# A change to a kernel

A Trainium2 kernel in raw Bass. Each change is traced through the code before it is run; then its result is given, and at the end why.

## The inputs

From the reference program:

~~~python
D_MODEL = 1024
BATCH = 1
SEQ = 512
DEPTH = 2
N_MIXERS = 2
HEAD_DIM = 64
N_HEADS = D_MODEL // HEAD_DIM
RWKV_DECAY_LORA = 64
RWKV_AAA_LORA = 64
RWKV_GATE_LORA = 128
RWKV_GN_EPS = 64e-5
MOBA_BLOCK = 256
MOBA_TOPK = 3
Q_CHUNK = 128
ROPE_THETA = 10000.0
MEM_TOKENS = 256
MEM_HEADS = 4
MEM_HEAD_DIM = D_MODEL // MEM_HEADS
MOE_GROUPS = 4
MOE_EXPERTS_PER_GROUP = 8
MOE_EXPERTS = MOE_GROUPS * MOE_EXPERTS_PER_GROUP
MOE_TOPK = 2
MOE_FF = D_MODEL // 2
MOE_ROW_BLOCK = 128
RMS_EPS = 1e-6
NEG_INF = -1e30
N_RWKV_LAYERS = (DEPTH + N_MIXERS - 1) // N_MIXERS
N_MOBA_LAYERS = DEPTH // N_MIXERS
kernel_name = "hybrid_rwkv7_moba_memxattn_hmoe"
F32 = jnp.float32
_drawn_inputs = setup_inputs
def setup_inputs(seed: int = 0) -> dict:
    key = jax.random.key(seed)
    ks = iter(jax.random.split(key, 40))
    D = D_MODEL
    def nrm(shape, scale):
        return jax.random.normal(next(ks), shape, F32) * scale
    def gain(shape):
        return 1.0 + nrm(shape, 0.05)
    NR, NM = N_RWKV_LAYERS, N_MOBA_LAYERS
    return {
        "x": nrm((BATCH, SEQ, D), 1.0),
        "mem": nrm((BATCH, MEM_TOKENS, D), 1.0),
        "positions": jnp.tile(jnp.arange(SEQ, dtype=jnp.int32)[None, :], (BATCH, 1)),
        "ln_mix": gain((DEPTH, D)),
        "ln_mem": gain((DEPTH, D)),
        "ln_memkv": gain((DEPTH, D)),
        "ln_ffn": gain((DEPTH, D)),
        "rw_mu": jax.random.uniform(next(ks), (NR, 6, D), F32),
        "rw_w0": nrm((NR, D), 0.5),
        "rw_w1": nrm((NR, D, RWKV_DECAY_LORA), D ** -0.5),
        "rw_w2": nrm((NR, RWKV_DECAY_LORA, D), 0.1 * RWKV_DECAY_LORA ** -0.5),
        "rw_a0": nrm((NR, D), 0.3),
        "rw_a1": nrm((NR, D, RWKV_AAA_LORA), D ** -0.5),
        "rw_a2": nrm((NR, RWKV_AAA_LORA, D), 0.1 * RWKV_AAA_LORA ** -0.5),
        "rw_g1": nrm((NR, D, RWKV_GATE_LORA), D ** -0.5),
        "rw_g2": nrm((NR, RWKV_GATE_LORA, D), RWKV_GATE_LORA ** -0.5),
        "rw_kk": 0.85 + nrm((NR, D), 0.05),
        "rw_ka": 1.0 + nrm((NR, D), 0.05),
        "rw_rk": nrm((NR, N_HEADS, HEAD_DIM), 0.3),
        "rw_wrkv": nrm((NR, 3, D, D), D ** -0.5),
        "rw_lnx_g": gain((NR, D)),
        "rw_lnx_b": nrm((NR, D), 0.01),
        "rw_wo": nrm((NR, D, D), D ** -0.5),
        "mb_wqkv": nrm((NM, D, 3 * D), D ** -0.5),
        "mb_wo": nrm((NM, D, D), D ** -0.5),
        "mx_wq": nrm((DEPTH, D, D), D ** -0.5),
        "mx_wkv": nrm((DEPTH, D, 2 * D), D ** -0.5),
        "mx_wo": nrm((DEPTH, D, D), D ** -0.5),
        "moe_wg": nrm((DEPTH, D, MOE_GROUPS), D ** -0.5),
        "moe_bg": nrm((DEPTH, MOE_GROUPS), 0.01),
        "moe_we": nrm((DEPTH, D, MOE_EXPERTS), D ** -0.5),
        "moe_be": nrm((DEPTH, MOE_EXPERTS), 0.01),
        "moe_w1": nrm((DEPTH, MOE_EXPERTS, D, MOE_FF), D ** -0.5),
        "moe_w3": nrm((DEPTH, MOE_EXPERTS, D, MOE_FF), D ** -0.5),
        "moe_w2": nrm((DEPTH, MOE_EXPERTS, MOE_FF, D), MOE_FF ** -0.5),
        "ln_f": gain((D,)),
    }
def setup_inputs(seed=0):
    import zlib
    import numpy as np
    out = dict(_drawn_inputs(seed))
    spreads = {}
    factors = {'ln_mem': 2.837, 'rw_w1': 3.755, 'rw_lnx_b': 2.853, 'moe_bg': 2.751, 'moe_be': 2.787}
    for name, (base, spread) in spreads.items():
        noise = np.random.default_rng([zlib.crc32(name.encode()), seed]).standard_normal(out[name].shape)
        drawn = base * np.exp(spread * noise) if base else spread * noise
        out[name] = __import__('jax').numpy.asarray(drawn.astype(out[name].dtype))
    for name, factor in factors.items():
        out[name] = (out[name] * factor).astype(out[name].dtype)
    return out
~~~

## The kernel

This version passes the check below. Parts that the changes do not touch are left out, as marked.

~~~python
import math
import concourse.bass as bass
import numpy as np
from concourse import mybir
from contextlib import ExitStack, nullcontext
F32 = mybir.dt.float32
F32R = mybir.dt.float32r
I32 = mybir.dt.int32
ALU = mybir.AluOpType
ACT = mybir.ActivationFunctionType
AX = mybir.AxisListType.X
P = 128
T, C, M = 512, 1024, 256
KT, TT, MT = C // P, T // P, M // P
L = 64
CH = T // L
PAIRS = KT
NH = C // L
HB = 512
# ... lines 20 to 47 left out
    both = lambda s: [(s, half, t) for half in range(2) for t in range(TT)]
# ... lines 49 to 78 left out
def attn_router_order(l):
    product = lambda m, *i: [("xattn_out", l, m, j) for j in i or (0, 1)]
    turned = lambda t: [("fn", l, t, half) for half in range(2)]
    route = lambda t: [("route", l, t)]
    return ([name for m in PRODUCTS[:-1] for name in product(m)] + product(3, 0) + turned(2) + product(3, 1) + turned(3)
            + route(2) + turned(0) + route(3) + turned(1) + route(0) + route(1))
def mix_order():
    turned = lambda t: [("mn", t, half) for half in range(2)]
    return turned(0) + [name for t in range(TT) for name in (turned(t + 1) if t + 1 < TT else []) + [("mq", 0, t)]]
def moba_order():
    scores = lambda p, q: [("ms", 2 * p + h, q) for h in range(2)] if p < PAIRS else []
    turned = lambda p, q: [("mp", 2 * p + h, q) for h in range(2)]
    values = lambda p: [("mo", p)] if p >= 0 else []
    spread = lambda p: [("eb", p)] if p >= 0 else []
    o = [name for q in range(TT) for name in scores(0, q)]
    for p in range(PAIRS):
# ... lines 95 to 115 stand in the diff
          mx_wkv, mx_wo, moe_wg, moe_bg, moe_we, moe_be, moe_w1, moe_w3, moe_w2, ln_f, out, stop=99):
    ctx = ExitStack()
    with ctx:
        def sb(name, shape, dt=F32):
            return ctx.enter_context(nc.sbuf_tensor(name, shape, dt))
        def sem(name):
            return ctx.enter_context(nc.semaphore(name))
# ... lines 123 to 131 left out
        XN = tiles(region(1), TT)
        HT = tiles(region(3), KT)
# ... lines 134 to 137 left out
        ident = sb("ident", [P, P])
        ones = sb("ones", [P, P])
        before = sb("before", [P, P])
# ... lines 141 to 152 left out
        bonus = sb("bonus", [P, PAIRS, CH])
# ... lines 154 to 177 left out
        ps = [ctx.enter_context(nc.psum_tensor(f"ps{i}", [P, HB], F32)) for i in range(8)]
# ... lines 179 to 200 left out
        pe_done = [sem(f"pe_done{g}") for g in range(2)]
        act_done = [sem(f"act_done{g}") for g in range(2)]
        dve_done = [sem(f"dve_done{g}") for g in range(2)]
# ... lines 204 to 235 left out
        def wait_filled(eng, name):
            eng.wait_ge(filled, WHERE[name] + 1)
        def wait_emptied(eng, name):
            g = WHERE[name]
            eng.wait_ge(emptied[g % 8], g // 8 + 1)
        def bank(name):
            return ps[WHERE[name] % 8]
# ... lines 243 to 248 left out
        GP = PAIRS // 2
        groups = []
        for g in range(2):
            views, end = {}, 0
            home = region(1 if g == 0 else 4, 2)
            for name, copies in ([("ar", 3), ("dec", 3)]
                                 + [(m, 2) for m in ("X", "Y", "Tm", "N", "K", "Bn", "bt", "kt")]
                                 + [(m, 1) for m in ("beta", "kappa", "gro", "rhs", "u", "S", "Yo")]):
                size = GP * L * (2 if name == "ar" else 1)
                made = []
                for _ in range(copies):
                    r = home[:, end:end + size]
                    end += size
                    made.append(r.rearrange("p (q s t) -> p q s t", q=GP, s=2) if name == "ar"
                                else r.rearrange("p (q t) -> p q t", q=GP))
                views[name] = made if copies > 1 else made[0]
            assert end <= 8192
            groups.append(views)
# ... lines 267 to 279 stand in the diff
            return by_chunk(r)[:, g * GP:(g + 1) * GP, c, :]
        qxT = tiles(R[0], KT)
        kxTs = [r[:, 0:2048].rearrange("p (k m) -> p k m", k=KT) for r in (RE, R[1])]
        xk0_w = [tiles(r, KT) for r in (R[3], region(3))]
        vx = R[1][:, 2048:4096].rearrange("p (m n) -> p m n", m=MT)
# ... lines 285 to 305 left out
        def tmp(*shape):
# ... lines 307 to 312 left out
            return r.rearrange(f"p ({' '.join(names)}) -> p {' '.join(names)}", **dict(zip(names, shape)))
# ... lines 314 to 327 left out
        def halves(w, last):
# ... lines 329 to 360 left out
        def unstacks(eng, copy, p, half):
            name = ("gn_t", p, half)
            wait_filled(eng, name)
            src = bank(name)[0:L, :].rearrange("p (c h t) -> p c h t", c=4, h=2)
            for hh in range(2):
                dst = HT[hh * L:(hh + 1) * L, p, half * 256:(half + 1) * 256].rearrange("p (c t) -> p c t", c=4)
# ... lines 367 to 381 left out
        def clear(eng, b):
            eng.memset(b["S"].rearrange("p q t -> p (q t)"), 0.0).then_inc(pre_done, 1)
# ... lines 384 to 390 left out
        def _(sp):
# ... lines 392 to 472 left out
                                 ).then_inc(lnx_loaded, 16)
            for g in range(2):
                wait_dve(sp, g, CH - 1, "kappa")
            load_mem(0)
            for half in range(2):
# ... lines 478 to 486 stand in the diff
            for l in range(2):
                if l == 1:
                    for _ in range(3):
                        load_pair(j)
                        j += 2
# ... lines 492 to 533 left out
        def _(pool):
# ... lines 535 to 544 left out
            triangle(ident[:], ident[:], ALU.not_equal, 1.0).then_inc(consts, 1)
# ... lines 546 to 574 left out
            for c in range(CH):
                for g in range(2):
                    wait_dve(pool, g, c, "beta")
# ... lines 578 to 586 left out
            for i in range(GS):
                pool.wait_ge(gn_scaled, i + 1)
                pool.tensor_tensor(sliced(r_all, i), sliced(r_all, i), sliced(ak_all, i), ALU.add).then_inc(gn_done, 1)
# ... lines 590 to 628 left out
        def _(act):
# ... lines 630 to 718 left out
            for half in range(2):
                for t in range(TT):
                    stack(v_all, ("v", half, t), half, t)
# ... lines 722 to 725 left out
            empties(A(hid_g, bank(("bonus",))[:], ACT.Copy), ("bonus",))
            for g in range(2):
                act.wait_ge(pre_done, 2)
                act.nop().then_inc(act_done[g], 1)
            A(gst[0:1, 0:1], ones[0:1, 0:1], ACT.Exp)
            half_bank = lambda g, i, h=0: (ps[4 * g + i][:, h * GP * L:(h + 1) * GP * L]
                                           .rearrange("p (q t) -> p q t", q=GP))
# ... lines 733 to 739 left out
            def mem_keys_out(l):
                for k in range(KT):
                    wait_filled(act, ("xk", l, k))
                    empties(A(kxTs[l][:, k], bank(("xk", l, k))[:, 0:M], ACT.Copy), ("xk", l, k))
            def exponentials(g, c):
                b = groups[g]
                if c == 0:
# ... lines 747 to 752 stand in the diff
            def crossed(dst, src, scale=1.0):
                for h in range(2):
                    to, at = slice(h * L, (h + 1) * L), slice((1 - h) * L, (2 - h) * L)
# ... lines 756 to 804 stand in the diff
                name = ("memT", 0, i)
                wait_filled(act, name)
                for h in range(2):
                    k = 2 * i + h
                    ins = A(memTs[0][:, k], bank(name)[:, h * M:(h + 1) * M], ACT.Copy, scale=col("ln_kv0", k))
                empties(ins, name)
            for i in range(GS):
                act.wait_ge(centred, i + 1)
                A(sliced(region(1), i), sliced(r_all, i), ACT.Square).then_inc(gn_sq, 1)
# ... lines 814 to 816 left out
            for p in range(PAIRS):
                for half in range(2):
                    if (2 * p + half) % 2 == 0:
                        unstacks(act, lambda o, i: A(o, i, ACT.Copy), p, half)
            for l in range(2):
                if l == 1:
# ... lines 823 to 826 left out
                    for t in range(TT):
# ... lines 828 to 830 left out
                        for k in range(4):
                            ins = A(HT[:, 4 + k, t * P:(t + 1) * P], bank(name)[:, k * P:(k + 1) * P], ACT.Copy,
                                    scale=col("ln_mix1", 4 + k))
                        empties(ins, name)
                    for s, dst in (("mk", km), ("mv", vm)):
                        for i in range(2):
                            name = (s, 1, i)
                            wait_filled(act, name)
                            A(dst[:, 2 + i, 0:HB], bank(name)[:], ACT.Copy)
                            empties(A(dst[:, i, 0:HB], bank(name)[:], ACT.Copy), name)
                    for p in range(KT):
                        wait_filled(act, ("mqT", p))
                        empties(A(qmT[:, p], bank(("mqT", p))[:], ACT.Copy), ("mqT", p))
# ... lines 844 to 915 left out
                for b in range(2):
                    A(hg[b].rearrange("p (a c) -> p a c", c=256), zero[0:BR].unsqueeze(1).to_broadcast([BR, C // 256, 256]),
                      ACT.Copy).then_inc(rows_cleared, 1)
# ... lines 919 to 924 left out
                def tanh(b, number):
                    act.wait_ge(up_done[l], number + 1)
                    A(th[b], ps[2 + b][:, 0:256], ACT.Tanh, scale=0.5).then_inc(th_done[l], 1)
                tanh(0, 0)
                for i, u, runs, _ in blocks(act, count):
                    b, number = u % 2, i * UNROLL + u
                    with runs(number):
                        act.wait_ge(hactT[l], number + 1)
                        A(hT[b], ps[4][:, 0:256], ACT.Copy).then_inc(hactT_out[l], 1)
                    with runs(number):
                        act.wait_ge(y_stored[l][b], i * (16 * UNROLL // 2) + (u // 2 * 16 + 16))
                        act.wait_ge(down_done[l], number + 1)
                        A(y[b], ps[5 + b][:], ACT.Copy).then_inc(y_out[l], 1)
# ... lines 938 to 941 left out
                A(gst[0:1, 0:1], ones[0:1, 0:1], ACT.Copy).then_inc(gathers_ended, 1)
# ... lines 943 to 946 left out
        def _(dve):
# ... lines 948 to 953 left out
            def norm_scale(norm):
# ... lines 955 to 958 left out
                for t in range(TT):
                    dst, src = XN[:, t], x[:, t]
                    if norm in NORM_FFN:
                        dst = dst.rearrange("p (k q) -> p k q", k=KT)
                        src = src.rearrange("p (q k) -> p k q", k=KT)
                    V.tensor_scalar(dst, src, rstd[:, t:t + 1], None, ALU.mult).then_inc(xn_ready, 1)
# ... lines 965 to 991 left out
            def t3(s):
# ... lines 993 to 996 left out
            def t2(s):
# ... lines 998 to 1002 left out
            def t4(s):
# ... lines 1004 to 1144 left out
            def decays():
                tmp = tiles(g_all, KT)
                for p in range(KT):
                    wait_emptied(dve, ("decay", p))
# ... lines 1149 to 1183 left out
            for p in range(KT):
# ... lines 1185 to 1194 left out
                V.scalar_tensor_tensor(tmp, tiles(r_all, KT)[:, p], col("rk", p), kraw, ALU.mult, ALU.mult
                                       ).then_inc(prod_ready, 1)
            wait_filled(dve, ("v", 1, TT - 1))
            clear(V, groups[1])
# ... lines 1199 to 1202 left out
            for even in range(2):
                for hh in range(2):
                    for t in range(TT):
                        last = V.tensor_copy(d[hh * 64:hh * 64 + 64, t, :, :, even], src[even * 64:even * 64 + 64, t, :, :, hh])
            empties(last, name)
# ... lines 1208 to 1214 stand in the diff
            def mem_scaled(l):
                dve.wait_ge(mem_loaded, 16 * (l + 1))
                if l == 0:
                    dve.wait_ge(mem_sq, MT)
                    V.tensor_scalar(mss[:], mss[:], 1.0 / C, RMS_EPS, ALU.mult, ALU.add).then_inc(mvar_ready, 1)
# ... lines 1220 to 1223 left out
            def prepare(g, c):
                b = groups[g]
                ar, dec = b["ar"][c % 3], b["dec"][c % 3]
                kk, ak, kc, rc = (chunk_of(r, g, c) for r in (kk_all, ak_all, k_all, r_all))
                wait_act(dve, g, c, "decay")
                V.tensor_tensor(ar[:, :, 0, 1:], kk[:, :, 1:], dec[:, :, :-1], ALU.mult).then_inc(dve_done[g], 1)
                V.tensor_copy(ar[:, :, 0, 0:1], kk[:, :, 0:1]).then_inc(dve_done[g], 1)
                V.tensor_tensor(ar[:, :, 1, :], rc, dec, ALU.mult).then_inc(dve_done[g], 1)
                wait_act(dve, g, c, "growth")
                if c:
                    wait_pe(dve, g, c - 1, "gram_k")
                V.tensor_tensor(b["beta"], ak, b["gro"], ALU.mult).then_inc(dve_done[g], 1)
                V.tensor_tensor(b["kappa"], kc, b["gro"], ALU.mult).then_inc(dve_done[g], 1)
            col_of = lambda g, s: ps[4 * g][:].rearrange("p (q s t) -> p q s t", q=GP, s=2)[:, :, s, :]
            def masked_b(g, c):
                b = groups[g]
                X, Tm, Bn = (b[m][c % 2] for m in ("X", "Tm", "Bn"))
                wait_pe(dve, g, c, "gram_b")
                V.tensor_tensor(X, col_of(g, 0), minus_strict, ALU.mult).then_inc(dve_done[g], 1)
                wait_dve(dve, g, c, "x0")
                V.tensor_tensor(Tm, X, unit, ALU.add).then_inc(dve_done[g], 1)
                V.tensor_tensor(Bn, col_of(g, 1), minus_incl, ALU.mult).then_inc(dve_done[g], 1)
            def masked_k(g, c):
                b = groups[g]
                wait_pe(dve, g, c, "gram_k")
                V.tensor_tensor(b["N"][c % 2], col_of(g, 0), strict, ALU.mult).then_inc(dve_done[g], 1)
                V.tensor_tensor(b["K"][c % 2], col_of(g, 1), incl, ALU.mult).then_inc(dve_done[g], 1)
# ... lines 1251 to 1290 stand in the diff
            per_row = lambda i: of(i).unsqueeze(2).to_broadcast([P, n_a, L])
            for i in range(GS):
                link(V.tensor_reduce(of(i), o(r_all, i), AX, ALU.add))
                link(V.tensor_scalar(of(i), of(i), 1.0 / L, None, ALU.mult))
                V.tensor_tensor(o(r_all, i), o(r_all, i), per_row(i), ALU.subtract).then_inc(centred, 1)
            dve.wait_ge(centred, GS)
            for i in range(GS):
                dve.wait_ge(gn_sq, i + 1)
                ins = V.tensor_reduce(of(i), o(region(1), i), AX, ALU.add)
# ... lines 1300 to 1303 left out
            dve.wait_ge(gates_done, 4 * CH)
            for i in range(GS):
                link(V.tensor_tensor(o(r_all, i), o(r_all, i), per_row(i), ALU.mult))
                V.tensor_tensor(sliced(r_all, i), sliced(r_all, i), sliced(g_all, i), ALU.mult).then_inc(gn_scaled, 1)
# ... lines 1308 to 1315 left out
            for l in range(2):
                if l == 1:
                    dve.wait_ge(sines_ready, 1)
                    u = [0]
                    def turn(dst, t, half, at):
                        at = at.rearrange("p (h j) -> p h j", j=32)
                        cs = cosn[:, t].unsqueeze(1).to_broadcast([P, 16, 32])
                        sn = sinn[:, t].unsqueeze(1).to_broadcast([P, 16, 32])
# ... lines 1324 to 1327 left out
                        A4, B4, D4 = (v.rearrange("p (h s) j -> p h s j", s=2) for v in
                                      (A_, B_, dst[:, t, half * HB:(half + 1) * HB].rearrange("p (h j) -> p h j", j=32)))
                        V.tensor_tensor(D4[:, :, 0], A4[:, :, 0], B4[:, :, 1], ALU.subtract)
                        V.tensor_tensor(D4[:, :, 1], A4[:, :, 1], B4[:, :, 0], ALU.add).then_inc(rotated, 1)
                    def turn_key(t, half):
                        steps = turn(km, t, half, km[:, t, half * HB:(half + 1) * HB])
# ... lines 1334 to 1336 left out
                    for half in range(2):
                        for t in range(TT):
                            name = ("mq", half, t)
                            wait_filled(dve, name)
                            steps = turn(qm, t, half, bank(name)[:])
# ... lines 1342 to 1633 left out
        def _(pe):
            nxt = [0]
            mm = nc.tensor.matmul
# ... lines 1637 to 1786 left out
            for t, scaled in enumerate(KSCALES):
                if t:
                    v_tile(1, t)
                for p in scaled:
                    finish(mm(start(("kscale", p))[:], lhsT=spread_sel[p // 2 * 32:p // 2 * 32 + 32, p % 2, :],
# ... lines 1792 to 1794 left out
            for v in range(2):
                for g in range(4):
                    ins = mm(d[32 * g:32 * g + 32, :], lhsT=pick[:, v, 0], rhs=tiles(region(1), KT)[:, 2 * g + v], start=v == 0,
# ... lines 1798 to 1801 left out
            for t in range(TT):
                ins = nc.tensor.transpose(d[:, t * P:(t + 1) * P], hid_g[:, t * P:(t + 1) * P], ident[:])
# ... lines 1804 to 1807 left out
            for g in range(2):
                pe.nop().then_inc(pe_done[g], 1)
            def each_head(dst, width, *terms):
                for q in range(GP):
                    for i, (lhs, rhs) in enumerate(terms):
                        for h in range(2):
                            r = slice(h * L, (h + 1) * L)
                            ins = mm(dst[r, q * width:(q + 1) * width], lhsT=lhs[r, q], rhs=rhs(r, q), start=i == 0,
                                     stop=i == len(terms) - 1)
                return ins
            of = lambda m: (lambda r, q: m[r, q])
            turn = lambda r, q: ident[r, r]
            def both_ways(across, own):
                (dst_a, lhs_a, rhs_a, width_a), (dst_o, lhs_o, rhs_o, width_o) = across, own
                for q in range(GP):
                    for h in range(2):
                        r, other = slice(h * L, (h + 1) * L), slice((1 - h) * L, (2 - h) * L)
                        a = mm(dst_a[other, q * width_a:(q + 1) * width_a], lhsT=lhs_a[r, q], rhs=rhs_a(r, q), start=True,
                               stop=True)
                        o = mm(dst_o[r, q * width_o:(q + 1) * width_o], lhsT=lhs_o[r, q], rhs=rhs_o(r, q), start=True,
# ... lines 1828 to 1898 stand in the diff
                    for i, (lhs, rhs) in enumerate(((rho, of(b["S"])), (K, v), (Bn, of(b["u"])))):
                        for h in range(2):
                            r, other = slice(h * L, (h + 1) * L), slice((1 - h) * L, (2 - h) * L)
                            o = mm(out_[other, cols], lhsT=lhs[r, q], rhs=rhs(r, q), start=i == 0, stop=i == 2)
                            if i < 2:
                                lhs_s, rhs_s = ((kt, v), (bt, of(b["u"])))[i]
                                s = mm(state[r, cols], lhsT=lhs_s[r, q], rhs=rhs_s(r, q), start=i == 0, stop=i == 1)
                s.then_inc(pe_done[g], 1)
                o.then_inc(pe_done[g], 1)
            for g in range(2):
# ... lines 1909 to 1940 stand in the diff
                    for s in range(2):
                        for m in range(MT):
                            pe.wait_ge(memn_ready, MT * l + m + 1)
                            k = 2 * i + s
                            ins = nc.tensor.transpose(d[:, s * M + m * P:s * M + (m + 1) * P],
# ... lines 1946 to 1953 stand in the diff
                    pe.wait_ge(xk0_loaded[j // 4], 16)
                d = start(("xk", 0, j))
                for k in range(KT):
                    if j == 0:
                        wait_emptied(pe, ("memT", 0, k // 2))
                    ins = mm(d[:, 0:M], lhsT=xk0_w[j // 4][:, k, (j % 4) * P:(j % 4 + 1) * P], rhs=memTs[0][:, k], start=k == 0,
                             stop=k == KT - 1)
                finish(ins)
            for p in range(PAIRS):
                pe.wait_ge(gn_done, p * GS // PAIRS + 1)
                for half in range(2):
                    d = start(("gn_t", p, half))
                    for c in range(4):
                        ins = nc.tensor.transpose(d[0:64, c * P:(c + 1) * P], by_chunk(r_all)[:, p, half * 4 + c, :],
                                                  ident[:])
# ... lines 1969 to 1973 left out
            for l in range(2):
                if l == 1:
                    def mix_turned(t, banks):
                        pe.wait_ge(xn_ready, 4 * 3 + t + 1)
                        for half in range(2):
                            for k in range(4):
                                c0 = (4 * half + k) * P
                                ins = nc.tensor.transpose(banks[half][:, k * P:(k + 1) * P], XN[:, t, c0:c0 + P], ident[:])
# ... lines 1982 to 1984 left out
                    for t in range(TT):
                        ahead = [start(("mn", t + 1, half)) for half in range(2)] if t + 1 < TT else None
# ... lines 1987 to 1989 left out
                        for k in range(KT):
                            if k == 5 and ahead:
# ... lines 1992 to 2111 left out
                def turned(t):
# ... lines 2113 to 2128 left out
                in_seven(("xattn_out", l), oxT, lambda k: wait_emptied(pe, ("xo", l, k // 2, k % 2)), lambda: turned(2))
# ... lines 2130 to 2159 left out
                def up(b, set_, number, turn, ks):
                    if 0 in ks:
                        pe.wait_ge(rowsT_out[l], number + 1)
                        pe.wait_ge(act_ready[l], number - 1 + PRE)
                        pe.wait_ge(e_w[l][3 * set_], turn * 16 + 16)
                        pe.wait_ge(e_w[l][3 * set_ + 1], turn * 16 + 16)
# ... lines 2166 to 2177 left out
                def down(b, set_, number, turn, hg_turn):
                    pe.wait_ge(hactT_out[l], number + 1)
                    pe.wait_ge(y_out[l], number - 1 + PRE)
                    pe.wait_ge(e_w[l][3 * set_ + 2], turn * 16 + 16)
# ... lines 2182 to 2206 left out
                for i, u, runs, past in blocks(pe, count):
                    b, number = u % 2, i * UNROLL + u
                    (set_, turn), (set_1, turn_1) = matrices(i, u, past), matrices(i, u + 1, past)
                    ahead = (1 - b, set_1, number + 1, turn_1)
# ... lines 2211 to 2235 left out
~~~

## The check

Each version is built for the chip and then run in the instruction-level simulator with its race detector on. The run must end, and the outputs must be finite and agree with the reference within bounds. A version can fail by a data race, a semaphore race, a deadlock, NaN or inf, wrong values, a read of memory that it has not written, or a refusal by the build. The simulator fills memory that was never written with NaN and refuses most reads of bytes that still belong to an earlier tile.

## Change 1, to the kernel above

~~~diff
--- before.py
+++ after.py
@@ -95,21 +95,23 @@
         for q in range(TT):
             o += scores(p + 1, q) + turned(p, q) + (spread(p - 1) if q == 0 else []) + (values(p - 1) if q == 1 else [])
     return o + spread(PAIRS - 1) + values(PAIRS - 1)
-def chunk_steps():
+def chunk_steps(g):
     pe, act, dve = [], [], []
-    of = lambda c, *steps: [(step, c) for step in steps if c < CH]
+    of = lambda c, *steps: [(step, c) for step in steps if 0 <= c < CH]
     prep = ("a_rest", "a_first", "rho", "beta", "kappa")
-    pe += of(0, "bt", "gram_b", "kt", "gram_k", "y0")
-    act += of(0, "decay", "growth") + of(1, "decay", "growth") + of(0, "bt", "kt", "y0")
-    dve += of(0, *prep, "x0", "t0", "bn", "n", "k") + of(1, *prep)
-    for c in range(CH):
-        ahead = lambda *steps: of(c + 1, *steps)
-        pe += ahead("bt", "gram_b") + of(c, "xy1") + ahead("kt", "gram_k") + of(c, "xy2", "t2", "xy3", "t3", "xy4")
-        pe += ahead("y0") + of(c, "t4", "y5", "t5", "rhs", "t6", "u", "s", "o")
-        act += of(c, "x1") + ahead("bt") + of(c, "x2") + ahead("kt") + of(c, "x3") + of(c + 2, "decay", "growth")
-        act += of(c, "x4") + ahead("y0") + of(c, "y5", "rhs", "u", "o")
-        dve += of(c, "y1") + ahead("x0", "t0", "bn") + of(c, "y2", "t2") + ahead("n", "k")
-        dve += of(c, "y3", "t3", "y4", "t4", "t5", "t6") + of(c + 2, *prep) + of(c, "s_add", "s")
+    pe += of(0, "turned", "gram_b", "y0", "gram_k")
+    act += of(0, "decay", "growth", "bt", "kt", "y0")
+    dve += of(0, *prep, "x0", "t0", "bn", "n", "k")
+    for c in range(CH + 1):
+        behind, ahead = (lambda *steps: of(c - 1, *steps)), (lambda *steps: of(c + 1, *steps))
+        pe += of(c, "xy1") + behind("rhs") + of(c, "xy2", "t2") + behind("u") + of(c, "xy3", "t3") + behind("s", "o")
+        pe += of(c, "xy4", "t4") + ahead("turned", "gram_b") + of(c, "y5", "t5") + ahead("y0", "gram_k") + of(c, "t6")
+        act += of(c, "x1") + (ahead("decay", "growth") + behind("rhs") if g == 0 else behind("rhs") + ahead("decay", "growth"))
+        act += of(c, "x2") + behind("u") + of(c, "x3")
+        act += behind("o") + of(c, "x4") + ahead("bt") + of(c, "y5") + ahead("kt", "y0")
+        dve += of(c, "y1") + (ahead(*prep) + of(c, "y2", "t2") if g == 0 else of(c, "y2", "t2") + ahead(*prep))
+        dve += of(c, "y3", "t3") + behind("s_add", "s") + of(c, "y4", "t4")
+        dve += ahead("x0", "t0", "bn") + of(c, "t5") + ahead("n", "k") + of(c, "t6")
     return [{step: i + 2 for i, step in enumerate(steps)} for steps in (pe, act, dve)]
 def trunk(nc, x_in, mem, positions, ln_mix, ln_mem, ln_memkv, ln_ffn, rw_mu, rw_w0, rw_w1, rw_w2, rw_a0, rw_a1,
           rw_a2, rw_g1, rw_g2, rw_kk, rw_ka, rw_rk, rw_wrkv, rw_lnx_g, rw_lnx_b, rw_wo, mb_wqkv, mb_wo, mx_wq,
@@ -267,13 +269,13 @@
         r_all, k_all, v_all = R[1], R[0], R[2]
         lam_all, ak_all, g_all, kk_all = R[3], R[4], R[5], region(3)
         by_chunk = lambda r: r.rearrange("p (q c t) -> p q c t", q=PAIRS, c=CH)
-        PE_AT, ACT_AT, DVE_AT = chunk_steps()
+        PE_AT, ACT_AT, DVE_AT = zip(*[chunk_steps(g) for g in range(2)])
         def wait_pe(eng, g, c, step):
-            eng.wait_ge(pe_done[g], PE_AT[step, c])
+            eng.wait_ge(pe_done[g], PE_AT[g][step, c])
         def wait_act(eng, g, c, step):
-            eng.wait_ge(act_done[g], ACT_AT[step, c])
+            eng.wait_ge(act_done[g], ACT_AT[g][step, c])
         def wait_dve(eng, g, c, step):
-            eng.wait_ge(dve_done[g], DVE_AT[step, c])
+            eng.wait_ge(dve_done[g], DVE_AT[g][step, c])
         def y_of(g, c, i):
             return groups[g]["Yo"] if i % 2 else groups[g]["Y"][c % 2]
         def chunk_of(r, g, c):
@@ -478,9 +480,9 @@
                 sp.dma_start(xk0_w[half], mx_wkv[0, :, half * HB:(half + 1) * HB].rearrange("(k p) n -> p k n", p=P)
                              ).then_inc(xk0_loaded[half], 16)
             for g in range(2):
-                sp.wait_ge(pe_done[g], 1 + len(PE_AT))
-                sp.wait_ge(act_done[g], 1 + len(ACT_AT))
-                sp.wait_ge(dve_done[g], 1 + len(DVE_AT))
+                sp.wait_ge(pe_done[g], 1 + len(PE_AT[g]))
+                sp.wait_ge(act_done[g], 1 + len(ACT_AT[g]))
+                sp.wait_ge(dve_done[g], 1 + len(DVE_AT[g]))
             load_pair(6)
             sp.wait_ge(gn_done, GS)
             j = 8
@@ -747,6 +749,8 @@
                     act.wait_ge(dve_done[g], 1)
                 else:
                     wait_dve(act, g, c - 1, "kappa")
+                if c >= 3:
+                    wait_dve(act, g, c - 3, "s")
                 lam = chunk_of(lam_all, g, c)
                 A(b["dec"][c % 3], lam, ACT.Exp).then_inc(act_done[g], 1)
                 A(b["gro"], lam, ACT.Exp, scale=-1.0).then_inc(act_done[g], 1)
@@ -756,49 +760,70 @@
                     ins = A(dst[to], src[at], ACT.Copy, scale=scale)
                 return ins
             def beta_out(g, c):
-                wait_pe(act, g, max(c - 1, 0), "xy1" if c else "gram_b")
-                crossed(groups[g]["bt"][c % 2], half_bank(g, 1, 1), -1.0).then_inc(act_done[g], 1)
+                wait_pe(act, g, c, "turned")
+                crossed(groups[g]["bt"][c % 2], half_bank(g, 3, 0), -1.0).then_inc(act_done[g], 1)
             def kappa_out(g, c):
-                wait_pe(act, g, max(c - 1, 0), "xy2" if c else "gram_k")
-                crossed(groups[g]["kt"][c % 2], half_bank(g, 1, 1)).then_inc(act_done[g], 1)
+                wait_pe(act, g, c, "turned")
+                crossed(groups[g]["kt"][c % 2], half_bank(g, 3, 1)).then_inc(act_done[g], 1)
             def y0_out(g, c):
                 wait_pe(act, g, c, "y0")
-                crossed(groups[g]["Y"][c % 2], half_bank(g, 0)).then_inc(act_done[g], 1)
-            for c in range(2):
-                for g in range(2):
-                    exponentials(g, c)
+                crossed(groups[g]["Y"][c % 2], half_bank(g, 1, 1)).then_inc(act_done[g], 1)
+            def x_out(g, c, i):
+                wait_pe(act, g, c, f"xy{i}")
+                crossed(groups[g]["X"][c % 2], half_bank(g, 1)).then_inc(act_done[g], 1)
+            def right_side_out(g, c):
+                wait_pe(act, g, c, "rhs")
+                A(groups[g]["rhs"], half_bank(g, 3), ACT.Copy).then_inc(act_done[g], 1)
+            def solved_out(g, c):
+                wait_pe(act, g, c, "u")
+                A(groups[g]["u"], half_bank(g, 3), ACT.Copy).then_inc(act_done[g], 1)
+            def out_out(g, c):
+                wait_pe(act, g, c, "o")
+                crossed(chunk_of(r_all, g, c), half_bank(g, 3)).then_inc(act_done[g], 1)
+            for g in range(2):
+                exponentials(g, 0)
             for g in range(2):
                 beta_out(g, 0)
-            for g in range(2):
                 kappa_out(g, 0)
             for g in range(2):
                 y0_out(g, 0)
-            for c in range(CH):
-                for i in range(4):
+            for c in range(CH + 1):
+                if c < CH:
                     for g in range(2):
-                        wait_pe(act, g, c, f"xy{i + 1}")
-                        crossed(groups[g]["X"][c % 2], half_bank(g, 1)).then_inc(act_done[g], 1)
-                    if i < 2 and c + 1 < CH:
+                        x_out(g, c, 1)
+                for g in range(2):
+                    if c + 1 < CH:
+                        exponentials(g, c + 1)
+                    if c:
+                        if g == 0:
+                            right_side_out(0, c - 1)
+                            right_side_out(1, c - 1)
+                if c < CH:
+                    for g in range(2):
+                        x_out(g, c, 2)
+                if c:
+                    for g in range(2):
+                        solved_out(g, c - 1)
+                if c < CH:
+                    for g in range(2):
+                        x_out(g, c, 3)
+                if c:
+                    for g in range(2):
+                        out_out(g, c - 1)
+                if c < CH:
+                    for g in range(2):
+                        x_out(g, c, 4)
+                    if c + 1 < CH:
                         for g in range(2):
-                            (beta_out, kappa_out)[i](g, c + 1)
-                    if i == 2 and c + 2 < CH:
+                            beta_out(g, c + 1)
+                    for g in range(2):
+                        wait_pe(act, g, c, "y5")
+                        A(y_of(g, c, 5), half_bank(g, 1), ACT.Copy).then_inc(act_done[g], 1)
+                    if c + 1 < CH:
                         for g in range(2):
-                            exponentials(g, c + 2)
-                if c + 1 < CH:
-                    for g in range(2):
-                        y0_out(g, c + 1)
-                for g in range(2):
-                    wait_pe(act, g, c, "y5")
-                    A(y_of(g, c, 5), half_bank(g, 2), ACT.Copy).then_inc(act_done[g], 1)
-                for g in range(2):
-                    wait_pe(act, g, c, "rhs")
-                    A(groups[g]["rhs"], half_bank(g, 0), ACT.Copy).then_inc(act_done[g], 1)
-                for g in range(2):
-                    wait_pe(act, g, c, "u")
-                    A(groups[g]["u"], half_bank(g, 2), ACT.Copy).then_inc(act_done[g], 1)
-                for g in range(2):
-                    wait_pe(act, g, c, "o")
-                    crossed(chunk_of(r_all, g, c), half_bank(g, 1)).then_inc(act_done[g], 1)
+                            kappa_out(g, c + 1)
+                        for g in range(2):
+                            y0_out(g, c + 1)
                 if c == CH - 2:
                     mem_std()
             for i in range(KT // 2):
@@ -1208,7 +1233,8 @@
             dve.wait_ge(pre_done, 2)
             for g in range(2):
                 V.nop().then_inc(dve_done[g], 1)
-            half_bank = lambda g, i: ps[4 * g + i][:, 0:GP * L].rearrange("p (q t) -> p q t", q=GP)
+            half_bank = lambda g, i, h=0: (ps[4 * g + i][:, h * GP * L:(h + 1) * GP * L]
+                                           .rearrange("p (q t) -> p q t", q=GP))
             strict, incl, minus_strict, minus_incl, unit = (
                 m.unsqueeze(1).to_broadcast([P, GP, L]) for m in
                 (m_strict[:], m_incl[:], m_minus[:, 0], m_minus[:, 1], eye[:]))
@@ -1251,40 +1277,54 @@
             def level(g, c, i):
                 Tm = groups[g]["Tm"][c % 2]
                 if i < 4:
-                    wait_pe(dve, g, c, f"xy{i + 1}")
+                    wait_pe(dve, g, c, f"t{i + 1}" if i else "xy1")
                     V.tensor_copy(y_of(g, c, i + 1), half_bank(g, 2)).then_inc(dve_done[g], 1)
                 if i:
-                    wait_pe(dve, g, c, f"t{i + 1}")
-                    V.tensor_tensor(Tm, half_bank(g, 3), Tm, ALU.add).then_inc(dve_done[g], 1)
+                    if i >= 4:
+                        wait_pe(dve, g, c, f"t{i + 1}")
+                    V.tensor_tensor(Tm, half_bank(g, 2, 1), Tm, ALU.add).then_inc(dve_done[g], 1)
+            def state_on(g, c):
+                S, dec = groups[g]["S"], groups[g]["dec"][c % 3]
+                wait_pe(dve, g, c, "s")
+                V.tensor_tensor(S, half_bank(g, 0), S, ALU.add).then_inc(dve_done[g], 1)
+                wait_dve(dve, g, c, "s_add")
+                V.tensor_tensor(S, S, dec[:, :, L - 1:L].to_broadcast([P, GP, L]), ALU.mult).then_inc(dve_done[g], 1)
             for g in range(2):
                 prepare(g, 0)
             for g in range(2):
                 masked_b(g, 0)
             for g in range(2):
                 masked_k(g, 0)
-            for g in range(2):
-                prepare(g, 1)
-            for c in range(CH):
-                for i in range(6):
+            for c in range(CH + 1):
+                if c < CH:
                     for g in range(2):
-                        level(g, c, i)
-                    if i < 2 and c + 1 < CH:
+                        level(g, c, 0)
+                    for i in range(1, 3):
+                        if c + 1 < CH:
+                            prepare(i - 1, c + 1)
                         for g in range(2):
-                            (masked_b, masked_k)[i](g, c + 1)
-                if c + 2 < CH:
+                            level(g, c, i)
+                if c:
                     for g in range(2):
-                        prepare(g, c + 2)
-                for g in range(2):
-                    S, dec = groups[g]["S"], groups[g]["dec"][c % 3]
-                    wait_pe(dve, g, c, "s")
-                    V.tensor_tensor(S, half_bank(g, 3), S, ALU.add).then_inc(dve_done[g], 1)
-                    wait_dve(dve, g, c, "s_add")
-                    V.tensor_tensor(S, S, dec[:, :, L - 1:L].to_broadcast([P, GP, L]), ALU.mult).then_inc(dve_done[g], 1)
+                        state_on(g, c - 1)
+                if c < CH:
+                    for g in range(2):
+                        level(g, c, 3)
+                    if c + 1 < CH:
+                        for g in range(2):
+                            masked_b(g, c + 1)
+                    for g in range(2):
+                        level(g, c, 4)
+                    if c + 1 < CH:
+                        for g in range(2):
+                            masked_k(g, c + 1)
+                    for g in range(2):
+                        level(g, c, 5)
                 if c == CH - 2:
                     mem_scaled(0)
             for g in range(2):
-                dve.wait_ge(act_done[g], 1 + len(ACT_AT))
-                dve.wait_ge(pe_done[g], 1 + len(PE_AT))
+                dve.wait_ge(act_done[g], 1 + len(ACT_AT[g]))
+                dve.wait_ge(pe_done[g], 1 + len(PE_AT[g]))
             n_a = 64 // GS
             o = lambda r, i: sliced(r, i).rearrange("p (a v) -> p a v", v=L)
             of = lambda i: gst[:, i * n_a:(i + 1) * n_a]
@@ -1828,71 +1868,72 @@
                                stop=True)
                 return a, o
             upper = slice(GP * L, 2 * GP * L)
+            halves = [(slice(h * L, (h + 1) * L), slice((1 - h) * L, (2 - h) * L)) for h in range(2)]
             def ahead_b(g, c):
                 b = groups[g]
-                wait_dve(pe, g, c, "beta")
-                if c:
-                    wait_act(pe, g, c - 1, "y0")
+                beta, ar = b["beta"], b["ar"][c % 3]
+                wait_dve(pe, g, c, "kappa")
                 if c >= 2:
                     wait_act(pe, g, c - 2, "o")
-                bt, gram = both_ways((ps[4 * g + 1][:, upper], b["beta"], turn, L),
-                                     (ps[4 * g], b["beta"], of(b["ar"][c % 3]), P))
-                bt.then_inc(pe_done[g], 1)
+                    wait_dve(pe, g, c - 2, "s_add")
+                for q in range(GP):
+                    for r, other in halves:
+                        gram = mm(ps[4 * g][r, q * P:(q + 1) * P], lhsT=beta[r, q], rhs=ar[r, q], start=True, stop=True)
+                    m = beta if q < 2 else b["kappa"]
+                    for p in range(2 * (q % 2), 2 * (q % 2) + 2):
+                        cols = slice((q // 2 * GP + p) * L, (q // 2 * GP + p + 1) * L)
+                        for r, other in halves:
+                            t = mm(ps[4 * g + 3][other, cols], lhsT=m[r, p], rhs=ident[r, r], start=True, stop=True)
+                t.then_inc(pe_done[g], 1)
                 gram.then_inc(pe_done[g], 1)
             def ahead_k(g, c):
                 b = groups[g]
-                wait_dve(pe, g, c, "kappa")
                 wait_dve(pe, g, c, "bn")
-                wait_act(pe, g, c, "bt")
-                kt, gram = both_ways((ps[4 * g + 1][:, upper], b["kappa"], turn, L),
+                if c:
+                    wait_act(pe, g, c - 1, "y5")
+                y0, gram = both_ways((ps[4 * g + 1][:, upper], b["X"][c % 2], turn, L),
                                      (ps[4 * g], b["kappa"], of(b["ar"][c % 3]), P))
-                kt.then_inc(pe_done[g], 1)
+                y0.then_inc(pe_done[g], 1)
                 gram.then_inc(pe_done[g], 1)
-            def y0_product(g, c):
-                return ps[4 * g], groups[g]["X"][c % 2], turn, L
-            def y0_first(g):
-                wait_dve(pe, g, 0, "k")
-                dst, lhs, rhs, width = y0_product(g, 0)
-                for q in range(GP):
-                    for h in range(2):
-                        r, other = slice(h * L, (h + 1) * L), slice((1 - h) * L, (2 - h) * L)
-                        ins = mm(dst[other, q * width:(q + 1) * width], lhsT=lhs[r, q], rhs=rhs(r, q), start=True, stop=True)
-                ins.then_inc(pe_done[g], 1)
             def square(g, c, i):
                 bank4, X, Y = ps[4 * g:4 * g + 4], groups[g]["X"][c % 2], y_of(g, c, i)
                 if i == 0:
                     wait_act(pe, g, c, "y0")
                     if c:
-                        wait_act(pe, g, c - 1, "o")
+                        wait_dve(pe, g, c - 1, "t6")
                 else:
                     wait_act(pe, g, c, f"x{i}")
-                    wait_dve(pe, g, c, f"y{i}")
-                if i == 2 and c + 1 < CH:
-                    wait_act(pe, g, c + 1, "kt")
+                    wait_dve(pe, g, c, f"t{i}" if 2 <= i < 4 else f"y{i}")
                 if i < 4:
                     both_ways((bank4[1], Y, of(X), L), (bank4[2], X, of(Y), L))[1].then_inc(pe_done[g], 1)
                 else:
-                    each_head(bank4[2], L, (X, of(Y))).then_inc(pe_done[g], 1)
+                    each_head(bank4[1], L, (X, of(Y))).then_inc(pe_done[g], 1)
             def times(g, c, i):
-                Y, Tm, dst = y_of(g, c, i), groups[g]["Tm"][c % 2], ps[4 * g + 3]
-                if i == 1:
-                    if c:
-                        wait_dve(pe, g, c - 1, "s")
-                else:
+                Y, Tm = y_of(g, c, i), groups[g]["Tm"][c % 2]
+                if i >= 4:
                     wait_dve(pe, g, c, f"t{i}")
                 if i == 5:
                     wait_act(pe, g, c, "y5")
-                if i == 3 and c + 1 < CH:
-                    wait_dve(pe, g, c + 1, "k")
-                    y0, t = both_ways(y0_product(g, c + 1), (dst, Y, of(Tm), L))
-                    y0.then_inc(pe_done[g], 1)
-                    t.then_inc(pe_done[g], 1)
+                each_head(ps[4 * g + 2][:, upper], L, (Y, of(Tm))).then_inc(pe_done[g], 1)
+            def right_side(g, c):
+                b = groups[g]
+                if c:
+                    wait_act(pe, g, c - 1, "o")
+                    wait_dve(pe, g, c - 1, "s")
                 else:
-                    each_head(dst, L, (Y, of(Tm))).then_inc(pe_done[g], 1)
+                    wait_dve(pe, g, 0, "k")
+                each_head(ps[4 * g + 3], L, (b["N"][c % 2], of(chunk_of(v_all, g, c))),
+                          (b["ar"][c % 3][:, :, 0], of(b["S"]))).then_inc(pe_done[g], 1)
+            def solved(g, c):
+                b = groups[g]
+                wait_act(pe, g, c, "rhs")
+                wait_dve(pe, g, c, "t6")
+                each_head(ps[4 * g + 3], L, (b["Tm"][c % 2], of(b["rhs"]))).then_inc(pe_done[g], 1)
             def out_and_state(g, c):
                 b = groups[g]
                 Bn, K, bt, kt = (b[m][c % 2] for m in ("Bn", "K", "bt", "kt"))
-                v, rho, out_, state = of(chunk_of(v_all, g, c)), b["ar"][c % 3][:, :, 1], ps[4 * g + 1], ps[4 * g + 3]
+                v, rho = of(chunk_of(v_all, g, c)), b["ar"][c % 3][:, :, 1]
+                out_, state = ps[4 * g + 3], ps[4 * g]
                 wait_act(pe, g, c, "u")
                 for q in range(GP):
                     cols = slice(q * L, (q + 1) * L)
@@ -1909,32 +1950,41 @@
                 ahead_b(g, 0)
             for g in range(2):
                 ahead_k(g, 0)
-            for g in range(2):
-                y0_first(g)
-            for c in range(CH):
-                for i in range(5):
+            for c in range(CH + 1):
+                if c < CH:
                     for g in range(2):
-                        if i < 2 and c + 1 < CH:
-                            (ahead_b, ahead_k)[i](g, c + 1)
-                        square(g, c, i)
-                        if i:
-                            times(g, c, i)
-                for g in range(2):
-                    b = groups[g]
-                    wait_act(pe, g, min(c + 1, CH - 1), "y0")
-                    if c:
-                        wait_dve(pe, g, c - 1, "s")
-                    each_head(ps[4 * g], L, (b["N"][c % 2], of(chunk_of(v_all, g, c))),
-                              (b["ar"][c % 3][:, :, 0], of(b["S"]))).then_inc(pe_done[g], 1)
-                for g in range(2):
-                    times(g, c, 5)
-                for g in range(2):
-                    b = groups[g]
-                    wait_act(pe, g, c, "rhs")
-                    wait_dve(pe, g, c, "t6")
-                    each_head(ps[4 * g + 2], L, (b["Tm"][c % 2], of(b["rhs"]))).then_inc(pe_done[g], 1)
-                for g in range(2):
-                    out_and_state(g, c)
+                        square(g, c, 0)
+                if c:
+                    for g in range(2):
+                        right_side(g, c - 1)
+                if c < CH:
+                    for g in range(2):
+                        square(g, c, 1)
+                        times(g, c, 1)
+                if c:
+                    for g in range(2):
+                        solved(g, c - 1)
+                if c < CH:
+                    for g in range(2):
+                        square(g, c, 2)
+                        times(g, c, 2)
+                if c:
+                    for g in range(2):
+                        out_and_state(g, c - 1)
+                if c < CH:
+                    for g in range(2):
+                        square(g, c, 3)
+                        times(g, c, 3)
+                        if c + 1 < CH:
+                            ahead_b(g, c + 1)
+                    for g in range(2):
+                        square(g, c, 4)
+                        times(g, c, 4)
+                    if c + 1 < CH:
+                        for g in range(2):
+                            ahead_k(g, c + 1)
+                    for g in range(2):
+                        times(g, c, 5)
             def mem_turned(l):
                 for i in range(KT // 2):
                     d = start(("memT", l, i))
@@ -1946,8 +1996,8 @@
                                                       memns[l][:, m, k * P:(k + 1) * P], ident[:])
                     finish(ins)
             for g in range(2):
-                pe.wait_ge(act_done[g], 1 + len(ACT_AT))
-                pe.wait_ge(dve_done[g], 1 + len(DVE_AT))
+                pe.wait_ge(act_done[g], 1 + len(ACT_AT[g]))
+                pe.wait_ge(dve_done[g], 1 + len(DVE_AT[g]))
             mem_turned(0)
             for j in range(KT):
                 if j % 4 == 0:
~~~

### Trace

1. The hunks in order.
- `chunk_steps(g)`: new step lists. `turned` replaces `bt`/`kt` on the PE list, and the back half of chunk c-1 is folded into trip c of `range(CH + 1)`.
- Wait helpers index `PE_AT[g]`, `ACT_AT[g]`, `DVE_AT[g]`; the sp end waits use per-g lengths.
- `exponentials`: extra wait on `s` of c-3.
- Scalar engine: `beta_out`/`kappa_out` read bank 4g+3, `y0_out` the upper half of bank 4g+1, y5 bank 4g+1, and rhs/u/o bank 4g+3.
- Vector engine: `half_bank` gains h, `level` reads both halves of bank 4g+2, `state_on` reads bank 4g, and the loop is reordered.
- PE: `ahead_b` interleaves gram and turned products, `ahead_k` makes y0, and there are new `right_side` and `solved`.
- PE end waits use per-g lengths.

2. Do the scalar lists match the code order? For g=0 at a middle trip c=3 the code gives x1(3), decay(4), growth(4), rhs(2), x2, u(2), x3, o(2), x4, bt(4), y5, kt(4), y0(4). For g=1, `right_side_out(1, c - 1)` is issued during the g=0 pass, before `exponentials(1, c + 1)`, so rhs(2) precedes decay(4). The list's two branches say exactly this. At c=8 only rhs, u and o of 7 remain. Equal.

3. Vector lists. g=0: y1, prep(c+1), y2, t2, y3, t3, s_add(c-1), s(c-1), y4, t4, x0/t0/bn(c+1), t5, n/k(c+1), t6. For g=1 prep falls after t2, since `prepare(i - 1, c + 1)` at i=2 runs before level 2. The list agrees. At c=0 `behind` asks for c=-1, and `0 <= c` filters it.

4. PE lists. The issue order of blocks is xy1, rhs(c-1), xy2, t2, u(c-1), xy3, t3, s and o(c-1), xy4, t4, ahead_b(c+1), y5, t5, ahead_k(c+1), t6. By blocks this agrees. Inside a block, the order of the two counted instructions must also agree.
- `both_ways`: each pass issues `a` then `o`, so the final `a` precedes the final `o`, matching y0 then gram_k.
- `out_and_state`: the last `s` is issued at i=1 and the last `o` at i=2, matching s then o.
- `ahead_b`: taken up next.

5. `ahead_b` for g=0, c=0, with GP=4. For each q the code issues two gram matmuls, then four turned ones. q=0 turns beta for p=0,1; q=1 turns beta for p=2,3; q=2 turns kappa for p=0,1; q=3 turns kappa for p=2,3. At q=3 the order is gram (r upper, r lower), then four `t` matmuls into `ps[3][other, cols]`, cols starting at (4+2)*64=384 and (4+3)*64=448. So the variable `gram` names an instruction that stands four places before the one `t` names. The increments are `t.then_inc(pe_done[g], 1)` and `gram.then_inc(pe_done[g], 1)`; each is tied to its own instruction, and the order of the two Python lines does not move them.

6. Values: the PE `nop` gives pe_done[0]=1. The list is `of(0, "turned", "gram_b", ...)`, so turned=2 and gram_b=3. The Trainium skill's TensorE page says matmuls start and complete in program order, so the last gram raises the count to 2 first, and the last `t` raises it to 3. A wait for "turned" (2) is therefore met by the gram, with the last four turned matmuls still to come. "gram_b" (3) really means both are done. The names are exchanged.

7. Who waits on "turned"? `beta_out` and `kappa_out`, both by `wait_pe(act, g, c, "turned")`. At c=0 the scalar engine runs `beta_out(0, 0)` then `kappa_out(0, 0)`. `kappa_out` reads `half_bank(0, 3, 1)`, columns 256 to 511 of ps[3], all 128 partitions. Columns 384 to 511 are written by the four matmuls after the counted gram.

8. Does some other wait order them? Before `kappa_out(0, 0)` the scalar engine has waited on dve_done for `exponentials` and on turned for g=0 only; `exponentials` waits on nothing the PE does later. Vector waits inherited through dve_done cannot help, since that wait is for prior vector work. `beta_out(1, 0)` waits on pe_done[1], which would imply ahead_b(0) is complete, but it is issued after `kappa_out(0, 0)`. Nothing closes it.

9. The bank rule adds a second face. `beta_out` reads columns 0 to 255 of the same bank, whose beta products are all complete by then, yet the PE still writes that bank and both partition halves. The Trainium skill's PSUM page says a TensorE write and a ScalarE read on one bank and quadrant collide even at disjoint columns. This holds for `beta_out(g, c+1)` on every trip too, because it follows only x4 and turned. `kappa_out(g, c+1)` comes after the y5 wait, a later PE instruction, so that trip's data are ordered.

10. Other banks. Could `out_and_state(c-1)` overwrite bank 4g before masked_k(c) has read it? `solved(c-1)` waits for t6 of c-1, and n/k of c precede t6 of c-1 in the vector list. Closed.
- rhs in bank 4g+3 follows `square(c, 0)`, which waits for y0 of c, after bt and kt of c. Closed.
- `ahead_b(c+1)` waits for o and s_add of c-1, covering banks 4g+3 and 4g.
- Bank 4g+2: square 1 waits y1, squares 2 and 3 wait t2 and t3, times 4 and 5 wait t4 and t5, and next square 0 waits t6. Closed.
- y0 in bank 4g+1 waits for `y5` of the previous chunk and `bn`; next square 0 waits for y0. Closed.

11. Is there a cycle? At trip 3 PE reaches `ahead_b(4)` needing kappa(4); prepare needs decay(4), issued after x1(3) for g=0 and after rhs(2) for g=1, both fed by earlier PE blocks. s(2) on the vector engine needs only PE's `out_and_state` block of chunk 2 and precedes y4. No cycle appears, and the last trip c=8 needs only rhs, u, s, o of 7.

12. Weighing: the order of work is sound and would end. The certain fault is the increment placement in `ahead_b`: on the first chunk `kappa_out(0, 0)` reads ps[3] columns that no semaphore orders after their writes, with the bank overlap of `beta_out` beside it. Stale values could follow, but a detector should meet the unordered access first. The forecast is a data race on PSUM bank 3.

Verdict before the run: it fails with a data race (chance of passing: 5 in 100).

### Result

The version failed with a data race.

~~~text
PsumBankConflict: PSUM bank conflict (core 0): Activation READ(ps3) and the earlier PE WRITE(ps3) both use PSUM bank 3, partitions 64-95, and nothing orders them: the earlier instruction is PE instruction #423 and engine Activation is only synchronized with PE instructions through #420.
Prior Instruction I-7988 :  PE Matmult out=[dt.float32@ps3_set+33216:[[512, 64], [1, 64]]] in=[dt.float32@ident_set:[[128, 64], [1, 64]], dt.float32@big_set+10944:[[49152, 64], [1, 64]]] start_tensor_calc=True stop_tensor_calc=True tile_size=(64, 64) tile_position=(0, 64) 
Current Instruction I-2043 : ACT Activation wait:S[pe_done0]>=2 out=[dt.float32@big_set+9472:[[49152, 64], [1, 256]]] in=[dt.float32@ps3_set+32768:[[512, 64], [1, 256]], 0, -1, 0] func=ActivationFunctionType.Copy 
~~~

## Trying a fix

Steps 5, 6 and 9 found it: `pe_done0` >= 2 means the last gram, #420; #423 is the third turned matmul after it, at ps3 partition 64, column 448. The reader is `beta_out(0, 0)` (scale -1, columns 0 to 255). Exchanging both PE list pairs makes "turned" count the last write.

~~~diff
--- before.py
+++ after.py
@@ -100,5 +100,5 @@
     of = lambda c, *steps: [(step, c) for step in steps if 0 <= c < CH]
     prep = ("a_rest", "a_first", "rho", "beta", "kappa")
-    pe += of(0, "turned", "gram_b", "y0", "gram_k")
+    pe += of(0, "gram_b", "turned", "y0", "gram_k")
     act += of(0, "decay", "growth", "bt", "kt", "y0")
     dve += of(0, *prep, "x0", "t0", "bn", "n", "k")
@@ -106,5 +106,5 @@
         behind, ahead = (lambda *steps: of(c - 1, *steps)), (lambda *steps: of(c + 1, *steps))
         pe += of(c, "xy1") + behind("rhs") + of(c, "xy2", "t2") + behind("u") + of(c, "xy3", "t3") + behind("s", "o")
-        pe += of(c, "xy4", "t4") + ahead("turned", "gram_b") + of(c, "y5", "t5") + ahead("y0", "gram_k") + of(c, "t6")
+        pe += of(c, "xy4", "t4") + ahead("gram_b", "turned") + of(c, "y5", "t5") + ahead("y0", "gram_k") + of(c, "t6")
         act += of(c, "x1") + (ahead("decay", "growth") + behind("rhs") if g == 0 else behind("rhs") + ahead("decay", "growth"))
         act += of(c, "x2") + behind("u") + of(c, "x3")
~~~

`beta_out` and `kappa_out` now wait for the last write to bank 4g+3. `masked_b` waits for the last gram of bank 4g, after which only bank 4g+3 is written until `ahead_k`, which waits for `bn`. The number of increments and the list lengths stay the same, and `ahead_b` issues the last gram and the last `t` with no wait between them, so no deadlock is added. The remaining risk is a later fault hidden by this early stop, such as a memory load in a left-out line; the printed bank and buffer reuses look closed. Chance of passing: 85 in 100.

The patched version passed the check.

The pass, with no run on a chip, confirms that the exchanged names order the bank reads. It cures the fault, gives up no overlap that the change sought, and printed lines show no further place to mend. "only bank 4g+3 is written until `ahead_k`" is false: `square(g, c, 4)` and `times(g, c, 4)` write banks 4g+1 and 4g+2 in between. It is bank 4g that stays unwritten. The hidden memory load was a guess at left-out lines.

## Why change 1 failed

An increment belongs to the instruction it is attached to, and matmuls complete in program order (the Trainium skill's TensorE page), so a step table has to follow issue order. Before the change `both_ways` issued its last `bt` before its last gram, as the list said, and `beta_out` waited for that gram or for a later `xy1`. On a chip, the PSUM page measured overlapping TensorE writes and ScalarE reads of one bank and quadrant to raise `PSUM_COLLISION` and return wrong data.

The trace in hindsight. Steps 5 and 6 decided it, by placing the counted gram four matmuls before the last `t`. The reported pair is step 9's bank overlap at `beta_out(0, 0)`, which comes before the `kappa_out` read that steps 7 and 12 put first.

Step 9 is false in "This holds for `beta_out(g, c+1)` on every trip too, because it follows only x4 and turned". For g=0 the scalar engine has already passed `x_out(1, c, 4)`. Its xy4 comes from `square(1, c, 3)`, issued after `ahead_b(0, c+1)`, so that read is ordered. Within the trips only g=1 is exposed, on trips 0 to 6; on the first chunk, before the loop, both groups are.

The patched version also closes the `kappa_out` read. The pass bears out step 11, which found no cycle, for the simulator.

To carry over. When a change interleaves two matmul streams that count on one semaphore, find the instruction that carries each increment, place these in issue order, and compare that with the order of names in the step table; check too that a step's carrier is the last instruction that its waiters rely on; the order of the `then_inc` lines says nothing.
